# A change to a kernel

A Trainium2 kernel in Tile. Each change is traced through the code before it is run; then its result is given, and at the end why.

## The inputs

From the reference program:

~~~python
D_MODEL = 2048
BATCH = 1
SEQ = 512
DEPTH = 2
N_MIXERS = 2
N_ATTN_LAYERS = (DEPTH + 1) // 2
N_RWKV_LAYERS = DEPTH // 2
N_VRES_LAYERS = max(N_RWKV_LAYERS - 1, 0)
DA_HEAD_DIM = 128
DA_VALUE_DIM = 2 * DA_HEAD_DIM
DA_HEADS = D_MODEL // DA_VALUE_DIM
DA_WIDTH = DA_HEADS * DA_VALUE_DIM
DA_IN_COLS = 4 * DA_WIDTH
ROPE_THETA = 10000.0
Q_BLOCK = 128
RW_HEAD_DIM = 64
RW_HEADS = D_MODEL // RW_HEAD_DIM
RW_WIDTH = RW_HEADS * RW_HEAD_DIM
DECAY_RANK = max(32, int(round(1.8 * D_MODEL ** 0.5 / 32)) * 32)
ICLR_RANK = max(32, int(round(1.8 * D_MODEL ** 0.5 / 32)) * 32)
VRES_RANK = max(32, int(round(1.3 * D_MODEL ** 0.5 / 32)) * 32)
RW_IN_COLS = 4 * RW_WIDTH + DECAY_RANK + ICLR_RANK
RW_SPLITS = [RW_WIDTH, 2 * RW_WIDTH, 3 * RW_WIDTH, 4 * RW_WIDTH, 4 * RW_WIDTH + DECAY_RANK]
GN_EPS = 64e-5
NORM_EPS = 1e-6
kernel_name = "hybrid_diffattn_rwkv7_interleaved"
F32 = jnp.float32
~~~

The reference program's inputs, by name, type and shape:

~~~text
x: float32 [1, 512, 2048]
positions: int32 [1, 512]
norm_w: float32 [2, 2048]
da_w_in: float32 [1, 2048, 8192]
da_q_gain: float32 [1, 128]
da_k_gain: float32 [1, 128]
da_lam_q1: float32 [1, 128]
da_lam_k1: float32 [1, 128]
da_lam_q2: float32 [1, 128]
da_lam_k2: float32 [1, 128]
da_subln_w: float32 [1, 256]
da_w_out: float32 [1, 2048, 2048]
rw_w_in: float32 [1, 2048, 8384]
rw_mu: float32 [1, 8384]
rw_w0: float32 [1, 2048]
rw_decay_up: float32 [1, 96, 2048]
rw_a0: float32 [1, 2048]
rw_iclr_up: float32 [1, 96, 2048]
rw_k_k: float32 [1, 2048]
rw_k_a: float32 [1, 2048]
rw_r_k: float32 [1, 32, 64]
rw_gn_w: float32 [1, 2048]
rw_gn_b: float32 [1, 2048]
rw_w_out: float32 [1, 2048, 2048]
rw_vres_down: float32 [0, 2048, 64]
rw_vres_mu: float32 [0, 64]
rw_v0: float32 [0, 2048]
rw_vres_up: float32 [0, 64, 2048]
~~~

## The kernel

This version passes the check below. Parts that the changes do not touch are left out, as marked.

~~~python
import math
from contextlib import ExitStack
import numpy as np
import concourse.bacc as _bacc
import concourse.bass as bass
import concourse.tile as tile
from concourse import mybir
from concourse._compat import with_exitstack
from concourse.bass_utils import run_bass_kernel_spmd
from concourse.masks import make_identity
F32 = mybir.dt.float32
F32R = mybir.dt.float32r
# ... lines 13 to 19 left out
P = 128
D = 2048
T = 512
KT = D // P
NT = T // P
NH = 8
# ... lines 26 to 52 left out
def load_w(g, raw, part, k0, ks, queue=None):
    w, c = part
    with g.tc.issue_after(g.last) if g.last and not queue else ExitStack():
        ld = (queue or g.nc.sync).dma_start(out=raw[:, ks.start : ks.stop], in_=w[c][:, k0 + ks.start : k0 + ks.stop])
    g.last = ld.ins if g.last and not queue else g.last
    return ld.ins
def add_w(g, raw, part, k0):
    w, c = part
    return g.nc.gpsimd.dma_start(out=raw[:], in_=w[c][:, k0 : k0 + KG], accum_op=ALU.add).ins
@urgent
def split_w(g, parts, kg, cols, k0, raw=None, fine=False, turn=None):
    nc = g.nc
    if raw is None:
        raw = g.wraw.tile([P, kg, cols], F32, name="wraw", tag="wraw")
        if turn:
            g.fetch(k0, kg)
        load_w(g, raw, parts, k0, slice(0, kg))
    hi = g.wh.tile([P, kg, cols], F32R, name="wh", tag="wh")
    lo = g.wl.tile([P, kg, cols], F32R, name="wl", tag="wl")
    for ks in [slice(k, k + 1) for k in range(kg)] if fine else [slice(0, kg)]:
        k = k0 + ks.start
# ... lines 74 to 91 left out
class Chain:
    def __init__(self, g, steps, delay=0):
        self.steps, self.wait = steps, delay
        g.chains.append(self)
    def step(self, g):
        with g.tc.high_priority(offset=SCAN):
            self.wait = next(self.steps, None)
        for on, done in enumerate((g.state, g.copied)):
            if done and g.later and g.later[0][0] == on:
                with g.tc.issue_after(done.ins):
# ... lines 102 to 117 left out
def unit_tok(g, aH, aL, parts, cols, npp=NT, more=None, late=True, turn=None, behind=None):
# ... lines 119 to 121 left out
    KG = 1024 // cols
    m = None
    for k0 in range(0, KT, KG):
        raw, fine = g.first.pop(0) if g.first else (None, False)
        wh, wl = split_w(g, parts, KG, cols, k0, raw, fine, turn)
        by_k = fine or more and late and k0 + KG == KT
        order = [(k, t) for k in range(KG) for t in range(NT)] if by_k else \
                [(k, t) for t in range(NT) for k in range(KG)]
        for i, (k, t) in enumerate(order):
            if more and i in (0, 2, 4):
                more(k0 + (k + 1 + i % 4 // 2 if by_k else KG + i // 2), m)
            kk = k0 + k
            s = slice(t * P, (t + 1) * P)
            with g.tc.issue_after(behind) if behind and not m else ExitStack():
                m = mm3(nc, pts[t][:, :cols], aH[kk][:, s], aL[kk][:, s], wh[:, k, :], wl[:, k, :],
                        kk == 0, kk == KT - 1, g)
    return pts
def rope_tables(g, aps):
# ... lines 140 to 143 left out
    rows = g.work.tile([P, 4, P], F32, name="ropein", tag="a", bufs=1)
# ... lines 145 to 148 left out
    inv = rows[:, 2, 0:64]
# ... lines 150 to 167 left out
    for i, nm in enumerate(("da_q_gain", "da_k_gain")):
        gn = rows[:, i]
# ... lines 170 to 176 left out
def lambda_full(g, aps):
# ... lines 178 to 180 left out
    for i in (1, 2):
# ... lines 182 to 186 left out
        nc.vector.reduce_sum(s[:], a[:], AX.X)
        nc.scalar.activation(s[:], s[:], AF.Exp)
        e.append(s)
# ... lines 190 to 192 left out
def copy_out(g, dst, ps):
    with g.tc.high_priority(offset=AHEAD):
        for d, p in zip(dst, ps):
            m = g.nc.scalar.copy(d, p[:])
    return m.ins
def head_qk(g, t1s, sq, ts):
    nc, w = g.nc, g.work
    n, at = len(ts), slice(ts[0], ts[-1] + 1)
    ss = g.small.tile([P, n, 4], F32, name="ss", tag="ss")
    rr = g.small.tile([P, n, 4], F32, name="rr", tag="rr")
    for i, t in enumerate(ts):
# ... lines 204 to 213 left out
        nc.vector.reduce_sum(ss[:, i, :], squares[:].rearrange("p (c d) -> p c d", c=4), AX.X)
# ... lines 215 to 240 left out
def head_vg(g, h, vg, G):
    nc, w = g.nc, g.work
    V = w.tile([P, NT, 256], F32R, name="V", tag="V", bufs=1)
    VL = w.tile([P, NT, 256], F32R, name="VL", tag="VL", bufs=1)
# ... lines 245 to 252 left out
    g.gated = ta.ins, gd.ins
    return V, VL, G
def attention(g, h, qkT, qkL, sq, V, VL, G, gap, rows=None, keys=()):
    nc, w = g.nc, g.work
    last, due = [], []
    blocks = [Ctx() for _ in range(NT)]
    def scores(t):
        b, N = blocks[t], (t + 1) * P
# ... lines 261 to 264 left out
        for c in range(2):
            s = g.ps.tile([P, 512], F32, name="sc", tag="pa", bufs=2)
            ts = slice(t * P, (t + 1) * P)
            mm3(nc, s[:, :N], qkT[:, c, ts], qkL[:, c, ts], qkT[:, 2 + c, 0:N], qkL[:, 2 + c, 0:N], True, True)
            nc.vector.tensor_tensor_reduce(
                out=s[:, :N], in0=s[:, :N], in1=g.mask[:, (NT - 1 - t) * P :], scale=1.0, scalar=NEG,
# ... lines 271 to 274 left out
            nc.scalar.activation(p_[:, :N], s[:, :N], AF.Exp, bias=nb[:, c : c + 1],
                                 scale=sq[:, t, c : c + 1], accum_out=sm[:, c : c + 1])
            pr.append(p_)
# ... lines 278 to 282 left out
        nc.vector.scalar_tensor_tensor(b.a[:, :N], pr[1][:, :N], rho[:], pr[0][:, :N], ALU.mult, ALU.add)
    def turn(t):
        b, N = blocks[t], (t + 1) * P
# ... lines 286 to 288 left out
        b.at = w.tile([P, 512], F32R, name="at", tag="at", bufs=1)
        b.al = w.tile([P, 512], F32R, name="al", tag="al", bufs=1)
        nc.scalar.copy(b.at[:, :N], pt[:, :N])
        nc.vector.tensor_sub(b.al[:, :N], pt[:, :N], b.at[:, :N].bitcast(F32))
# ... lines 293 to 309 left out
    def turn_y(t):
# ... lines 311 to 315 left out
        if rows is None:
            if h == NH - 2:
                if t == 0:
                    last.append(w.tile([P, NT, 2, 2, P], F32R, name="yT", tag="sA2", bufs=1))
                hi, lo = last[0][:, t, 0], last[0][:, t, 1]
# ... lines 321 to 329 left out
            due.append((1, ts, lo))
# ... lines 331 to 333 left out
        if t == 0:
            last.extend([[g.hp.tile([P, T], F32R, name=n, tag=n) for n in ("hH", "hL")] for _ in range(2)])
        for c, (hh, hl) in enumerate(last):
# ... lines 337 to 362 left out
    if rows is not None:
        rows += last
# ... lines 365 to 371 left out
def split_rows(g, src, tags, bufs, n=KT, late=KT, behind=()):
    out = []
    for k in range(n):
        yr = g.work.tile([P, T], F32, name="yr", tag=tags[k % len(tags)], bufs=bufs)
        g.nc.sync.dma_start(out=yr[:], in_=src[k * P : (k + 1) * P, :])
        with ExitStack() as after:
            for ins in behind if k >= late else ():
                after.enter_context(g.tc.issue_after(ins))
            out.append(split_row(g, yr[:]))
    return out
NH4 = 8
KG = 2
def input_sums(g, pairs, late):
    nc, w = g.nc, g.work
    if not late:
# ... lines 387 to 397 left out
        g.sums = {"S1": parts("sA", "sA2"), "S2": parts("sB", "sB2"),
                  "S4": parts("dd0H", "dd0L", "dd1H", "dd1L", "sC2"),
                  "S3": [(g.hH[k][:, 256:512], g.hL[k][:, 256:512]) for k in range(NH4)]}
    def put(nm, k, o, scale=1.0):
        hi, lo = g.sums[nm][k]
# ... lines 403 to 410 left out
    for k in range(NH4):
        (a, b), (c, d) = [(pairs[k][:, i, 0:256], pairs[k][:, i, 256:512]) for i in range(2)]
        if late:
            with g.tc.high_priority(offset=SCAN if k < 2 else 0):
                put("S3", k, a, norm(k))
# ... lines 416 to 418 left out
        put("S1", k, d)
        mixed(d, a, minus[:, k : k + 1], ALU.add)
        put("S2", k, d)
        nc.vector.scalar_tensor_tensor(c, c, norm(k + NH4), d, ALU.mult, ALU.add)
        put("S4", k, c)
        nc.vector.tensor_sub(a, a, b)
def first_tiles(g, aps, h):
    g.Ts = [g.work.tile([P, KG, 512], F32, name="T" + "abcd"[i], tag="T" + "abcd"[i], bufs=1) for i in range(NH4 // KG)]
    for i, t in enumerate(g.Ts):
        load_w(g, t, qk_cols(aps, h), i * KG, slice(0, KG))
def take(g, acc, ps, op=ALU.add, of=None):
    with g.tc.high_priority(offset=SCAN):
        for a, p, o in zip(acc, ps, of or acc):
            g.nc.vector.tensor_tensor(out=a, in0=o, in1=p[:], op=op)
def unit_head(g, aps, h, t1s, sq, turned):
    nc = g.nc
    c1, c2 = qk_cols(aps, h), vg_cols(aps, h)
    acc1 = g.work.tile([P, 2, 512], F32, name="acc1", tag="acc1", bufs=1)
    acc = [None, None, acc1[:, 0], acc1[:, 1]]
    q = [t[:] for t in t1s]
    N = NH4 // KG
    last = h == NH - 1
    def pair():
        return [g.pp.tile([P, 512], F32, name="pp", tag="pp") for _ in range(2)]
    def load(i, k0, parts):
        pool, tag, bufs = (g.work, "Te", 1) if i == N - 1 else (g.wraw, "wraw", 3)
        raw = pool.tile([P, KG, 512], F32, name="wraw", tag=tag, bufs=bufs)
        g.loaded = load_w(g, raw, parts, k0 + i * KG, slice(0, KG))
        return raw
    def split(raw):
        return split_w(g, None, KG, 512, 0, raw)
    def block(k0, t0):
        return lambda k, t: [x[k0 + k][:, t0 + t * P : t0 + (t + 1) * P] for x in (g.hH, g.hL)]
    def form(nm, i):
        return lambda k, t: [x[:, t * P : (t + 1) * P] for x in g.sums[nm][i * KG + k]]
    def products(out, lhs, raw, start=False, end=False):
        wt = split(raw)
        for t in range(2):
            first = start
            for lo in range(2):
                for k in range(KG):
                    for x in lhs(k, t)[: 2 - lo]:
                        m = nc.tensor.matmul(out[t][:], x, wt[lo][:, k, :], start=first, stop=end and lo == 1 and k == KG - 1,
# ... lines 462 to 464 left out
    def all_groups(out, lhs, raw, start=False, end=False, then=None, also=None):
        added = None
        for i in range(N):
            r = raw(i)
            products(out, lhs(i), r, start and i == 0, end and i == N - 1)
            adds = [(r, then, i)] if then else []
            if also:
                adds += [(also[n], (c2, 0), n) for n in ((0,), (), (), (1, 2, 3))[i]]
            for x, k0, n in adds:
                with g.tc.issue_after(added) if added else ExitStack():
                    added = add_w(g, x, k0[0], k0[1] + n * KG)
    def s4(out, keep, start=False, end=False):
        def raw(i):
            keep.append(load(i, NH4, c2))
            if last and i == 0:
                g.reloaded = g.loaded
            return keep[-1]
        all_groups(out, lambda i: form("S4", i), raw, start, end, None if last else (c2, 0))
    chained = lambda i: g.Ts[i]
    y = pair()
    all_groups(y, lambda i: block(NH4 + i * KG, 0), lambda i: load(i, NH4, c1), True, True)
    copy_out(g, q[:2], y)
    y = pair()
    all_groups(y, lambda i: block(i * KG, 0), chained, True, False, (c2, 0))
    take(g, q[:2], y)
    X = pair()
    all_groups(X, lambda i: form("S1", i), chained, True, last, (c2, NH4))
    copy_out(g, acc[2:], X)
    b22 = []
    if last:
        b22 += [load(i, NH4, c2) for i in range(N)]
    else:
        s4(X, b22, end=True)
        G, acc[:2] = gates(g)
        copy_out(g, acc[:2], X)
    all_groups(y, lambda i: form("S2", i), chained, then=(c1, NH4), also=last and b22)
    if last:
        G, acc[:2] = gates(g)
    take(g, acc[:2], y, ALU.subtract, acc[2:] if last else None)
    def square():
        X = pair()
        all_groups(X, lambda i: block(NH4 + i * KG, 256), chained, True, True)
        return X
    def third():
        for i in range(N):
            products(y, form("S3", i), b22[i], end=i == N - 1)
        take(g, acc[2:], y, ALU.subtract)
    head_qk(g, t1s, sq, [0, 1])
    if last:
        copy_out(g, q[2:], square())
        third()
        take(g, q[2:], y)
        head_qk(g, t1s, sq, [2, 3])
        turned()
        X = pair()
        s4(X, [], True, True)
        take(g, acc[:2], X)
        return head_vg(g, h, acc, G)
    turned()
    third()
    copy_out(g, q[2:], y)
    values = head_vg(g, h, acc, G)
    X = square()
    first_tiles(g, aps, h + 1)
    take(g, q[2:], X)
    head_qk(g, t1s, sq, [2, 3])
    return values
class Rows:
    def __init__(self, pairs, i):
        self.pairs, self.i = pairs, i
    def __getitem__(self, k):
# ... lines 536 to 544 stand in the diff
                    nc.vector.tensor_add(r[:, k], *(x[:].bitcast(F32) for x in src[k0 + k]))
        else:
            with g.tc.issue_after(g.begun):
                nc.gpsimd.dma_start(out=r, in_=src[k0 * P : (k0 + KG) * P, :].rearrange("(k p) t -> p k t", p=P))
    (a, b), (c, d) = [(r[:, :, 0:256], r[:, :, 256:512]) for r in rows]
    out = {}
    for nm, o, x, y, op in (("S1", d, b, d, ALU.subtract), ("S3", b, a, b, ALU.subtract),
                            ("S2", d, d, a, ALU.subtract), ("S4", c, c, d, ALU.add)):
        with g.tc.issue_after(g.rowsplit):
            nc.vector.tensor_tensor(out=o, in0=x, in1=y, op=op)
        tags = homes[i][nm]
        n = KG if len(tags) < 2 * KG else 1
        if len(tags) == 1:
            pool, t, m = tags[0]
            both = pool.tile([P, 2, n, 256], F32R, name="f" + nm, tag=t, bufs=m)
            at = [both[:, 0], both[:, 1]]
        else:
            at = [pool.tile([P, n, 256], F32R, name="f" + nm, tag=t, bufs=m)[:] for pool, t, m in tags]
        out[nm] = []
        for x in range(KG // n):
            hi, lo, v = at[2 * x], at[2 * x + 1], o[:, x * n : (x + 1) * n]
            nc.scalar.copy(hi, v)
# ... lines 567 to 573 stand in the diff
            for t in range(2):
                aH, aL = lhs(k, t)
                mm3(nc, out[t][:], aH, aL, wt[0][:, k, :], wt[1][:, k, :], first and k == 0, end and k == KG - 1,
                    g, True)
    def block(k0, t0):
        return lambda k, t: [x[:, t0 + t * P : t0 + (t + 1) * P] for x in rows[k0 + k]]
    def prod(out, i, form, raw, first=False, end=False):
# ... lines 581 to 592 stand in the diff
    def take(nm, ps, op=ALU.add):
# ... lines 594 to 633 stand in the diff
    take("22", X, ALU.subtract)
    done("22")
    take("21", X)
    for i in range(N):
        if i == last and begin:
            begin(g.m)
        prod(z, i, "22", Ts[i], i == 0, i == last)
    take("21", z)
    done("21")
def loader(g, w, homes):
    homes = list(homes)
    def load(k0, c):
        homes.append(homes.pop(0))
        pool, tag, bufs = homes[-1]
        raw = pool.tile([P, KG, 512], F32, name="wraw", tag=tag, bufs=bufs)
        load_w(g, raw, (w, c), k0, slice(0, KG))
        return raw
    return load
def flat(t):
    n = "abc"[: len(t.shape) - 1]
    n = " ".join(n)
    return t[:].rearrange(f"p {n} -> p ({n})").rearrange("p (k c) -> p k c", k=KG)
def layer0(g, aps):
    nc, tc = g.nc, g.tc
    lx = ExitStack()
    g.lc = lx.enter_context(tc.tile_pool(name="lc0", bufs=1))
    with ExitStack() as cx:
        g.work = cx.enter_context(tc.tile_pool(name="work", bufs=2))
        t1_tile = lambda: g.work.tile([P, 512], F32, name="t1", tag="t1", bufs=4)
        pairs = [g.work.tile([P, 2, T], F32, name="pair", tag=tag, bufs=1)
                 for tag in ("acc1", "G", "V", "VL", "Ta", "Tb", "Tc", "Td")]
        xT = [p[:, i] for i in range(2) for p in pairs]
        ss = g.const.tile([P, NT], F32, name="ss0")
        def load_x(k, n):
            for k in range(k, k + n):
                with tc.issue_after(g.last) if g.last else ExitStack():
                    g.last = nc.sync.dma_start(out=xT[k], in_=aps["xT"][:, k]).ins
        def load_first(k0, ks, queue=None):
            return load_w(g, g.first[k0 // 2][0], qk_cols(aps, 0), k0, ks, queue)
# ... lines 673 to 678 left out
        with tc.high_priority(offset=AHEAD):
            g.first += [(g.wraw.tile([P, 2, 512], F32, name="wraw", tag="wraw"), i == 0) for i in range(3)]
# ... lines 681 to 684 left out
            g.last = load_w(g, g.first[0][0], qk_cols(aps, 0), 0, slice(0, 1), nc.sync)
            warmed = warm_up(10)
            on = g.small.tile([P, 1], F32, name="on", tag="so")
# ... lines 688 to 699 left out
        def turn(n, a, d):
            for k in range(len(g.hH), len(g.hH) + n):
                with tc.high_priority(offset=AHEAD), tc.issue_after(a), tc.issue_after(d):
                    g.made.append(make_h(g, xT[k], k))
        qk0 = unit_tok(g, g.hH, g.hL, qk_cols(aps, 0), 512, turn=turn, behind=warmed)
        g.last = None
# ... lines 706 to 721 left out
        nc.vector.reduce_sum(ss[:], sc[:], AX.X)
# ... lines 723 to 740 left out
        before = None
        for h in range(NH):
# ... lines 743 to 755 left out
            else:
# ... lines 757 to 759 left out
                input_sums(g, pairs, False)
# ... lines 761 to 767 left out
                input_sums(g, pairs, True)
# ... lines 769 to 774 left out
        rows = []
        for k in range(KT - 2):
            rows.append([g.hp.tile([P, T], F32R, name=n, tag=n) for n in ("hH", "hL")])
            for x, d in zip(rows[k], g.ys):
                with tc.issue_after(g.reloaded):
                    loaded = nc.sync.dma_start(out=x[:].bitcast(F32), in_=d[k * P : (k + 1) * P, :]).ins
        ch = Chain(g, attention(g, h, *before, 20, rows, rest), 16)
        def all_rows(n, _):
            if n >= KT - 1:
                ch.finish(g)
        yH, yL = Rows(rows, 0), Rows(rows, 1)
        g.ssx = g.const.tile([P, NT, 4], F32, name="ssx")
        g.hH, g.hL, xs = [], [], []
        def new_x(cb):
# ... lines 789 to 792 left out
            xs.append(xq)
# ... lines 794 to 800 left out
        sums = []
        one = lambda *tags: [(g.const if t[:2] == "dd" else g.work, t, {"t1": 4, "th": 2, "gs": 2}.get(t, 1))
                             for t in tags]
        homes = ({"S1": one("dd0H", "dd0L"), "S2": one("VL"), "S4": one("t1", "t1"), "S3": one("t1", "t1")},
                 {"S1": one("Td"), "S2": one("sA2"), "S4": one("acc1"), "S3": one("Ta")},
                 {"S1": one("at", "al"), "S2": one("sC2"), "S4": one("dd1H", "dd1L"),
                  "S3": one("Tc")})
        def all_sums(n, _):
            if n >= 4 * len(sums) + 2 and len(sums) < NS // KG:
                frow = g.work.tile([P, 2, KG, 512], F32, name="frow", tag=("qkT", "qkL")[len(sums) % 2],
                                   bufs=1)
                sums.append(sum_forms(g, rows, len(sums), [frow[:, i] for i in range(2)], homes))
# ... lines 813 to 820 left out
        acc = {nm: [xq[c][:, 2 * t + i, :] for i in range(2)] for nm, (t, c) in PLACES.items()}
        def done(nm):
# ... lines 823 to 825 left out
        def banks(i):
            if i < 2:
                return [g.pp.tile([P, 512], F32, name="pp", tag="pp") for _ in range(2)]
            return [g.ps.tile([P, 512], F32, name="z", tag="pa", bufs=2) for _ in range(2)]
        T2 = g.work.tile([P, KG, 512], F32, name="T2", tag="Tb", bufs=1)
        load = loader(g, aps["da_w_out"], ((g.wraw, "wraw", 3), (g.work, "V", 1), (g.wraw, "wraw", 3),
                                              (g.work, "G", 1), (g.wraw, "wraw", 3)))
# ... lines 833 to 836 left out
        def normalise(half):
            with tc.high_priority(offset=SOLVE if half.start else 0):
                nc.vector.reduce_sum(ss[:, half], g.ssx[:, half], AX.X)
# ... lines 840 to 844 left out
        def more_h(n, m):
            for k in range(len(g.hH), min(n, KT)):
# ... lines 847 to 853 left out
                with tc.high_priority(offset=AHEAD):
                    make_h(g, ps[:], KT + k)
        def half_h(k, half, m, bank=(g.ps, "pa", 2)):
# ... lines 857 to 865 left out
            for i in range(2):
                with tc.high_priority(offset=AHEAD if half else SOLVE):
                    make_h(g, ps[:, 256 * i : 256 * i + 256], KT + k + i, k + i, half)
        def begin(m):
# ... lines 870 to 875 left out
        seven(g, aps["da_w_out"], load, rows, sums, 2, 3, acc, [flat(g.C), flat(g.S), T2], banks, done, begin)
# ... lines 877 to 879 left out
        def products(k, wt, s, m):
            for c in range(2):
                wh, wl = [x[:, k % 4, c * RK : (c + 1) * RK] for x in wt]
                m = mm3(nc, pts[c][:RK, s], wh, wl, g.hH[k][:, s], g.hL[k][:, s],
                        k == 0 and s.start == 0, k == KT - 1, g, True)
            return m
        m, wts = g.m, []
        turns = [(k, half) for half in range(2) for k in range(0, KT // 2, 2)]
        for i, (k, half) in enumerate(turns):
            if 0 < i < len(turns) - 1:
                half_h(*turns[i + 1], m)
            elif i:
                more_h(KT // 2 + 1, m)
            if half == 0 and k % 4 == 0:
                wts.append(split_w(g, lora, 4, 2 * RK, k))
            for kk in (k, k + 1):
                m = products(kk, wts[kk // 4], slice(256 * half, 256 * half + 256), m)
        for k in range(KT // 2, KT):
            if k % 4 == 0:
                wts.append(split_w(g, lora, 4, 2 * RK, k))
# ... lines 900 to 902 left out
        for i in range(2):
# ... lines 904 to 906 left out
            g.dwda.append(split_act(g, m[:RK, :], g.const, f"dd{i}"))
    lx.close()
def make_h(g, ps, col, k=None, half=None):
    nc = g.nc
    if not half:
        g.hH.append(g.hp.tile([P, T], F32R, name="hH", tag="hH"))
        g.hL.append(g.hp.tile([P, T], F32R, name="hL", tag="hL"))
# ... lines 914 to 919 left out
def split_act(g, src, pool, tag):
    nc = g.nc
    hh = pool.tile(list(src.shape), F32R, name="sH" + tag, tag=tag + "H", bufs=1)
    hl = pool.tile(list(src.shape), F32R, name="sL" + tag, tag=tag + "L", bufs=1)
    nc.scalar.copy(hh[:], src)
    nc.vector.tensor_sub(hl[:], src, hh[:].bitcast(F32))
    return hh, hl
def unit_chan(g, parts, cols, step=P, more=None, behind=(0, None), pts=None):
# ... lines 928 to 930 left out
    KG = 8 if cols == P else 4
    m = None
    for k0 in range(0, KT, KG):
        wh, wl = split_w(g, parts, KG, cols, k0)
        for k, c in [(k, c) for k in range(KG) for c in range(n)]:
            s = slice(c * step, (c + 1) * step)
            kk = k0 + k
            if more and c == 0:
                more(kk + 2, m)
            m = mm3(nc, pts[c][:step, :], wh[:, k, s], wl[:, k, s], g.hH[kk][:], g.hL[kk][:],
                    kk == 0, kk == KT - 1, g)
# ... lines 942 to 945 left out
def shift_mix(g, ps, rows, mu, omu, tag, bufs=2):
    nc, w = g.nc, g.work
    o_ = w.tile([P, T], F32, name="mix" + tag, tag=tag, bufs=bufs)
    nc.scalar.activation(o_[:rows, :], ps[:rows, :], AF.Copy, scale=omu)
    nc.vector.scalar_tensor_tensor(o_[:rows, 1:], ps[:rows, 0 : T - 1], mu, o_[:rows, 1:], ALU.mult, ALU.add)
    return o_
C = 64
NC_ = T // C
HALF = 32
# ... lines 955 to 958 left out
def rwkv_consts(g, aps):
# ... lines 960 to 969 left out
    with g.tc.issue_after(g.gated[1]):
# ... lines 971 to 986 left out
def rwkv_masks(g):
# ... lines 988 to 991 left out
    g.TT = [c.tile([P, NC_, 2, C], F32, name=f"TT{i}") for i in range(2)]
    for TT in g.TT:
        nc.gpsimd.memset(TT[:], 0.0)
    g.hdec = c.tile([P, 1], F32, name="hdec")
    nc.gpsimd.memset(g.hdec[:], -0.5 * DECAY)
    bones = g.work.tile([P, P], F32, name="bones", tag="X", bufs=1)
# ... lines 998 to 1012 left out
def stage1(g, j, k, up):
# ... lines 1014 to 1018 left out
    for i, nm in enumerate(("hw0", "ha0")):
# ... lines 1020 to 1024 left out
        th.append(o)
# ... lines 1026 to 1029 left out
    p.E = w.tile([P, NC_, C + 1], F32, name="E", tag="E", bufs=1)
    p.gam = g.small.tile([P, NC_], F32, name="gam", tag="gam", bufs=3)
    p.AR = w.tile([P, NC_, 2, C], F32, name="AR", tag="AR", bufs=3)
    p.BK = w.tile([P, NC_, 2, C], F32, name="BK", tag="BK", bufs=1)
# ... lines 1034 to 1039 left out
    def exponentials():
        nc.scalar.activation(p.E[:, :, 0], m[:], AF.Exp, scale=-1.0)
        nc.scalar.activation(p.E[:, :, 1:], l[:], AF.Exp)
        nc.scalar.activation(l[:], l[:], AF.Exp, scale=-1.0)
        nc.scalar.activation(p.f[:], tha[:], AF.Identity, bias=col("omka"), scale=col("hka"))
    def queries():
        nc.vector.tensor_mul(p.f[:], p.f[:], k[:])
        nc.vector.scalar_tensor_tensor(p.AR[:, :, 0, :], ch(k[:]), col("nkk"), p.E[:, :, 0:C], ALU.mult, ALU.mult)
        nc.vector.tensor_mul(l[:], ch(k[:]), l[:])
    def scales():
        for i in range(2):
            nc.scalar.activation(p.BK[:, :, i, :], ch(tha[:]), AF.Identity, bias=col(f"bk_b{i}"),
                                 scale=col(f"bk_s{i}"))
    def keys():
        nc.vector.tensor_mul(p.BK[:], p.BK[:], l[:, :, None, :].to_broadcast([P, NC_, 2, C]))
        p.k2 = w.tile([P, T], F32, name="k2", tag="k2", bufs=1)
        nc.scalar.activation(p.k2[:], k[:], AF.Square, scale=col("kk"))
# ... lines 1057 to 1060 left out
def stage2(g, j, r, p):
# ... lines 1062 to 1065 left out
    with g.tc.high_priority(offset=2 * SOLVE if 0 < j <= LAG else 0):
        nc.vector.tensor_mul(p.AR[:, :, 1, :], r[:].rearrange("p (c t) -> p c t", c=NC_), p.E[:, :, 1:])
    nc.vector.scalar_tensor_tensor(r[:], r[:], col("hrk"), p.f[:], ALU.mult, ALU.mult)
    p.rf = r
def gram(g, j, p, before):
    nc, w, BK = g.nc, g.work, p.BK
    ps = g.ps.tile([P, 512], F32, name="pt", tag="pa", bufs=1)
    for t in range(NT):
        nc.tensor.matmul(ps[t * 32 : t * 32 + 32, :P], g.ones[:, C - 16 : C + 16].bitcast(F32),
                         p.k2[:, t * P : (t + 1) * P], start=True, stop=True, tile_position=(0, t * 32))
    ss = w.tile([P, P], F32, name="ssl", tag="ssl", bufs=1)
    with g.tc.high_priority(offset=SOLVE):
# ... lines 1078 to 1082 left out
    p.G = w.tile([P, NC_, 2, 2, C], F32, name="G1", tag="G1", bufs=2)
    p.BKT = w.tile([P, NC_, P], F32, name="BKT", tag="BKT", bufs=2)
    halves = []
    for c0, tag in ((0, "pb"), (4, "pc")):
        gp = [g.ps.tile([P, 512], F32, name="gp", tag=tag, bufs=2) for _ in range(2)]
        halves.append((c0, gp))
        for i in range(4):
            for h, r_ in ((0, slice(0, C)), (1, slice(C, P))):
                m = nc.tensor.matmul(gp[h][:, i * P : (i + 1) * P], BK[r_, c0 + i, :, :], p.AR[r_, c0 + i, :, :],
# ... lines 1092 to 1098 left out
    with g.tc.high_priority(offset=SOLVE if j == D // P - 1 else 0):
# ... lines 1100 to 1112 left out
def turn_keys(g, p, c0):
    nc = g.nc
    ps = g.ps.tile([P, 512], F32, name="pt", tag="pb", bufs=2)
    for i in range(4):
        nc.tensor.transpose(ps[:, i * P : (i + 1) * P], p.BK[:, c0 + i].rearrange("p s t -> p (s t)"), g.ident[:])
    nc.scalar.copy(p.BKT[:, c0 : c0 + 4], ps[:].rearrange("p (c k) -> p c k", c=4))
@ahead(SOLVE)
def t_solve(g, j, p, split):
    nc, w = g.nc, g.work
    NQ = HALF // NG
    LT = w.tile([P, HALF + 1, HALF], F32, name="LT", tag="LT", bufs=1)
    Tm = w.tile([P, NQ, HALF], F32, name="Tm", tag="Tm", bufs=1)
    tmp = w.tile([P, NQ * HALF], F32, name="tmpl", tag="tmpl", bufs=1)
    for i in range(NG):
        ld = nc.gpsimd.dma_start(out=LT[i * 32 : i * 32 + 32], in_=g.ltd[j % 2].rearrange("b h c s t -> (b h c) s t"))
    n2 = LT[:, HALF, :]
    nc.vector.tensor_scalar(n2, n2, 1e-24, None, ALU.max)
    nc.vector.reciprocal(n2, n2)
    nc.gpsimd.memset(Tm[:], 0.0)
    tf = Tm[:].rearrange("p q t -> p (q t)")
    for i in range(NG):
        nc.gpsimd.memset(tf[i * 32 : i * 32 + 32, i :: HALF + NG], 1.0)
    def steps(a, b):
        for i in range(a, b):
            n, s = HALF - 1 - i, i // NG + 1
            tt = tmp[:, : n * s].rearrange("p (a b) -> p a b", a=s)
            nc.vector.scalar_tensor_tensor(tt, LT[:, i : i + 1, i + 1 :].to_broadcast([P, s, n]), n2[:, i : i + 1],
                                           Tm[:, 0:s, i : i + 1].to_broadcast([P, s, n]), ALU.mult, ALU.mult)
            nc.vector.tensor_add(Tm[:, 0:s, i + 1 :], Tm[:, 0:s, i + 1 :], tt)
    def parts():
        for a, b in zip(PARTS, PARTS[1:]):
            with g.tc.high_priority(offset=SOLVE), g.tc.issue_after(g.state.ins) if a and split else ExitStack():
                steps(a, b)
                if b == HALF - 1:
                    g.solved = nc.vector.tensor_mul(Tm[:], Tm[:], n2[:, None, :].to_broadcast([P, NQ, HALF])).ins
                    nc.sync.dma_start(out=g.td[j % 2].rearrange("q l t -> l q t"), in_=Tm[:])
# ... lines 1149 to 1155 left out
def t_combine(g, j, p, lead):
    nc, w, TT = g.nc, g.work, g.TT[j % 2]
    for h in range(2):
        for half in range(2):
            o, l0 = half * HALF, half * 16 + h * NC_
            g.blocks = nc.sync.dma_start(
                out=TT[h * C + o : h * C + o + HALF, :, h, o : o + HALF],
                in_=g.td[j % 2].rearrange("q (g l) t -> (q g) l t", g=NG)[:, l0 : l0 + NC_, :]).ins
    T1 = w.tile([P, NC_, HALF], F32, name="T1", tag="T1", bufs=1)
    X = w.tile([P, NC_, HALF], F32, name="X", tag="X", bufs=1)
    px = g.ps.tile([P, 512], F32, name="px", tag="pd", bufs=1)
    yield lead
    for h in range(2):
        r_ = slice(h * C, h * C + C)
        with g.tc.issue_after(g.centred) if g.centred else ExitStack():
            nc.vector.transpose(T1[r_], TT[r_, :, h, 0:HALF])
    yield GAP_T
    N = NC_ * HALF
    blocks = [(h, h * C, slice(h * C, h * C + HALF), slice(h * C + HALF, h * C + C)) for h in range(2)]
    for c in range(NC_):
        for h, b0, lo, hi in blocks:
            nc.tensor.matmul(px[hi, c * HALF : (c + 1) * HALF], p.G[lo, c, 0, h, HALF:C], T1[lo, c, :],
                             start=True, stop=True, tile_position=(b0, b0 + HALF))
    for _, _, _, hi in blocks:
        g.lower = nc.scalar.copy(X[hi], px[hi, :N].rearrange("p (c s) -> p c s", c=NC_)).ins
# ... lines 1181 to 1185 left out
    for c in range(NC_):
        for h, b0, lo, hi in blocks:
            nc.tensor.matmul(px[lo, N + c * HALF : N + (c + 1) * HALF], X[hi, c, :], TT[hi, c, h, HALF:C],
                             start=True, stop=True, tile_position=(b0 + HALF, b0))
    for h, b0, lo, _ in blocks:
        nc.scalar.copy(TT[lo, :, h, HALF:C], px[lo, N:].rearrange("p (c s) -> p c s", c=NC_))
    yield GAP_T
def stage_v(g, j, p, vps):
    nc, w = g.nc, g.work
    col = lambda n: g.prm[n][:, j : j + 1]
    ps = g.ps.tile([P, 512], F32, name="pt", tag="pd", bufs=1)
    sum_channels(g, ps[:], g.ones[:], p.rfs)
    v = shift_mix(g, vps, P, *mus(g, 2, j), "v", 1)
    p.y = w.tile([P, T], F32, name="y", tag="y", bufs=4)
    with g.tc.high_priority(offset=2 * SOLVE if 0 < j <= LAG else 0):
        nc.vector.tensor_mul(p.y[:], ps[:], v[:])
    nc.scalar.activation(p.y[:], p.y[:], AF.Identity, bias=col("hgb"))
    p.v = v
def turn_values(g, p):
    nc, w, v = g.nc, g.work, p.v
    p.VS = w.tile([P, NC_, 2, C], F32, name="VS", tag="VS", bufs=2)
    ps = g.ps.tile([P, 512], F32, name="pt", tag="pd", bufs=1)
    for t in range(NT):
        nc.tensor.transpose(ps[:, t * P : (t + 1) * P], v[:, t * P : (t + 1) * P], g.ident[:])
    pv = ps[:].rearrange("p (t h n) -> p t h n", t=NT, h=2)
    for h in range(2):
        for par in range(2):
            nc.scalar.copy(p.VS[(1 - h) * C : (2 - h) * C, par : NC_ : 2, h, :], pv[par * C : par * C + C, :, h, :])
def gate(g, j, gps, tag="v", later=None):
    nc, w = g.nc, g.work
    gt = shift_mix(g, gps, P, *mus(g, 3, j), tag, 1)
    th = w.tile([P, T], F32, name="thg", tag="thg", bufs=1)
    nc.scalar.activation(th[:], gt[:], AF.Tanh, scale=0.5)
    def weighted():
        with g.tc.issue_after(g.solved) if later else ExitStack():
# ... lines 1221 to 1230 stand in the diff
    def steps():
        yield from t_combine(g, j, p, lead)
        yield from scan_pair(g, j, p, gap, gap_s, dict(others))
    p.chain = Chain(g, steps(), delay)
    return p.chain
def scan_pair(g, j, p, gap, gap_s, others):
    nc, w, VS = g.nc, g.work, p.VS
    both = lambda ap: ap.rearrange("p h n -> p (h n)")
    p.SA = w.tile([P, NC_ - 1, C], F32, name="SA", tag="SA", bufs=1)
    for h, r_ in HEADS:
        g.begun = nc.gpsimd.memset(VS[r_, 0, h, :], 0.0).ins
    for c in range(NC_):
        sm = g.ps.tile([P, 512], F32, name="sm", tag="pa", bufs=1)
        nc.tensor.matmul(sm[:, 0:P], both(p.G[:, c, 0]), both(VS[:, c]), start=True, stop=True)
        rhs = w.tile([P, C], F32, name="rhs", tag="rhs", bufs=2)
        for h, r_ in HEADS:
            nc.scalar.copy(rhs[r_, :], sm[r_, h * C : h * C + C])
        if c:
            for h, r_ in HEADS:
                nc.gpsimd.tensor_copy(p.SA[r_, c - 1, :], VS[r_, c, h, :])
        if 0 < c < NC_ - 1:
            Sg = w.tile([P, C], F32, name="Sg", tag="Sg", bufs=2)
            nc.gpsimd.tensor_scalar(Sg[:], p.SA[:, c - 1, :], p.gam[:, c : c + 1], None, ALU.mult)
        yield gap
        nc.tensor.matmul(sm[:, P : P + C], both(g.TT[j % 2][:, c]), rhs[:], start=True, stop=True)
        for h, r_ in HEADS:
            g.copied = nc.scalar.copy(VS[r_, c, h, :], sm[r_, P : P + C])
# ... lines 1258 to 1261 left out
        nc.tensor.matmul(sm[:, o : o + P], p.BKT[:, c, :], both(VS[:, c]), start=True, stop=True)
# ... lines 1263 to 1286 left out
def centre(g, p):
    nc, w, Y = g.nc, g.work, p.Y
    s1 = g.small.tile([P, NT, 2], F32, name="s1", tag="s1", bufs=3)
    p.yc = w.tile([P, 2 * NT, C], F32, name="yc", tag="yc", bufs=1)
    for h in range(2):
        yg = Y[h][:, : NT * C].rearrange("p (t n) -> p t n", t=NT)
        nc.vector.reduce_sum(s1[:, :, h], yg, AX.X)
        nc.vector.tensor_scalar(s1[:, :, h], s1[:, :, h], 1.0 / C, None, ALU.mult)
        c = nc.vector.tensor_sub(p.yc[:, h::2, :], yg, s1[:, :, h : h + 1].to_broadcast([P, NT, C]))
    g.centred = c.ins
def group_norm(g, j, p):
    p.chain.finish(g)
    nc, w, yc = g.nc, g.work, p.yc
    NG = 2 * NT
    sq = w.tile([P, NG, C], F32, name="ysq", tag="ysq", bufs=1)
    nc.scalar.activation(sq[:], yc[:], AF.Square)
    var = g.small.tile([P, NG], F32, name="var", tag="var", bufs=3)
    nc.vector.reduce_sum(var[:], sq[:], AX.X)
# ... lines 1305 to 1307 left out
    nc.vector.tensor_mul(yc[:], yc[:], rs[:, :, None].to_broadcast([P, NG, C]))
def finish_y(g, j, p, bank=("pd", 1)):
    nc, yc = g.nc, p.yc
    ps = g.ps.tile([P, 512], F32, name="pt", tag=bank[0], bufs=bank[1])
    for t in range(NT):
        nc.tensor.transpose(ps[:, t * P : (t + 1) * P], yc[:, 2 * t : 2 * t + 2, :].rearrange("p h n -> p (h n)"),
                            g.ident[:])
    nc.vector.scalar_tensor_tensor(p.y[:], ps[:], g.prm["hgw"][:, j : j + 1], p.y[:], ALU.mult, ALU.add)
def layer1(g, aps):
    nc, tc = g.nc, g.tc
    with ExitStack() as cx:
        g.lc = cx.enter_context(tc.tile_pool(name="lc1", bufs=1))
        g.work = cx.enter_context(tc.tile_pool(name="work1", bufs=2))
        rwkv_masks(g)
        w = g.work
        pairs = []
        def proj(i, j, **k):
            return unit_chan(g, (aps["rw_w_in"], i * KT + j), P, **k)[0]
        def begin(j):
            c0 = j * P
            u = g.wraw.tile([RK, 2, P], F32, name="upw", tag="wraw")
# ... lines 1329 to 1331 left out
            pairs.append(stage1(g, j, shift_mix(g, proj(1, j), P, *mus(g, 1, j), "k", 1), up))
# ... lines 1333 to 1337 left out
        def weigh():
            for i, weighted in weights:
                gated(g, i, pairs[i], weighted())
            weights.clear()
        begin(0)
        r = receptances(0)
        for j in range(D // P):
            p = pairs[j]
            if j:
                others = [(0, lambda p=p: turn_keys(g, p, 0)), (1, lambda p=p: turn_keys(g, p, 4)),
                          (2, lambda p=p: turn_values(g, p))]
                if j > LAG + 1:
                    others[0] = (0, lambda p=p, i=j - 2: (turn_keys(g, p, 0), finish_y(g, i, pairs[i])))
                elif j > 1:
                    others.append((3, lambda i=j - 2: finish_y(g, i, pairs[i])))
# ... lines 1353 to 1357 left out
                chain(g, j - 1, pairs[j - 1], 5, *gaps, others, leads.get(j, GAP_D - GAP_T)).step(g)
            stage2(g, j, r, p)
            normed = j > LAG + 1 and pairs[j - 2].chain.wait is None
            if normed:
                group_norm(g, j - 2, pairs[j - 2])
            def behind(m, j=j, p=p, normed=normed):
                if j > 1:
                    pairs[j - 2].chain.finish(g)
                with tc.issue_after(m.ins):
                    gram(g, j, p, j > LAG + 1 and pairs[j - 1].chain)
                with tc.issue_after(g.lower) if normed else ExitStack():
                    p.rfs = split_act(g, p.rf[:], w, "x")
                mask_gram(g, p, 0)
                loaded = t_solve(g, j, p, LAG < j < D // P - 1)
                with tc.issue_after(loaded):
                    mask_gram(g, p, 1)
                if j > 1 and not normed:
                    group_norm(g, j - 2, pairs[j - 2])
            stage_v(g, j, p, proj(2, j, behind=(18, behind)))
            if j == 0:
                turn_keys(g, p, 0)
                turn_keys(g, p, 4)
                turn_values(g, p)
            if j == 1:
                first = gate_of(0, "g0")
            if j + 1 < D // P:
                begin(j + 1)
            if j > LAG:
                weights.append((j - LAG, gate(g, j - LAG, proj(3, j - LAG), later=True)))
            if j + 1 < D // P:
                r = receptances(j + 1)
            weigh()
            if j == LAG:
                gated(g, 0, pairs[0], first)
        chain(g, j, p, 24, 5, 5, lead=24)
        gps = proj(3, j - 1)
        group_norm(g, j - 1, pairs[j - 1])
        gts = [gate(g, j - 1, gps)]
# ... lines 1396 to 1402 stand in the diff
            if n >= 4 and len(rows) == KT - 2:
                rows.append(split_row(g, gts[0][:]))
# ... lines 1405 to 1425 stand in the diff
            pts = unit_tok(g, yH, yL, (aps["rw_w_out"], cb), 512, 2, more=(all_rows, all_sums)[cb],
                           late=cb == 0)
            for t in range(NT):
                if not cb:
                    xr = w.tile([P, 512], F32, name="xr1", tag=("r", "k", "th0", "th1")[t], bufs=1)
                elif t % 2 == 0:
                    xr = wide = w.tile([P, 2, 512], F32, name="xr1", tag="AR", bufs=3)
                xr = wide[:, t % 2, :] if cb else xr
                with tc.issue_after(g.blocks):
                    nc.sync.dma_start(out=xr[:], in_=g.xd[t * P : (t + 1) * P, cs])
                nc.vector.tensor_add(xr[:], xr[:], pts[t][:])
                nc.scalar.dma_start(out=aps["out"][t * P : (t + 1) * P, cs], in_=xr[:])
        acc = {}
        for nm in ("11", "21", "22", "12"):
            t, c = PLACES[nm]
            a = w.tile([P, 2, 512], F32, name="acc", tag="AR", bufs=3)
            nc.sync.dma_start(out=a[:], in_=g.xd[t * 256 : t * 256 + 256, 1024 + c * 512 : 1536 + c * 512].rearrange(
                "(t p) c -> p t c", p=P))
            acc[nm] = [a[:, i, :] for i in range(2)]
        def done(nm):
            t, c = PLACES[nm]
            for i, a in enumerate(acc[nm]):
                r0 = (2 * t + i) * P
                nc.scalar.dma_start(out=aps["out"][r0 : r0 + P, 1024 + c * 512 : 1536 + c * 512], in_=a)
        def banks(i):
# ... lines 1451 to 1460 stand in the diff
    g.nc, g.tc = nc, tc
    g.last, g.first, g.centred = None, [], None
    g.chains, g.later, g.state, g.copied = [], [], None, None
    g.const = ctx.enter_context(tc.tile_pool(name="const", bufs=1))
    g.hp = ctx.enter_context(tc.tile_pool(name="hp", bufs=16))
    g.wraw = ctx.enter_context(tc.tile_pool(name="wrawp", bufs=3))
    g.wh = ctx.enter_context(tc.tile_pool(name="whp", bufs=2))
    g.wl = ctx.enter_context(tc.tile_pool(name="wlp", bufs=2))
    g.small = ctx.enter_context(tc.tile_pool(name="small", bufs=2))
    dr = ctx.enter_context(tc.tile_pool(name="dr", bufs=1, space=DRAM))
    g.ys = [dr.tile([D - 256, T], F32, name=f"ys{i}") for i in range(2)]
    g.yd2 = dr.tile([D, T], F32, name="yd2")
    g.xd = aps["x1"] if "x1" in aps else dr.tile([T, D], F32, name="xd")
    g.ltd = dr.tile([2, 2, 2, NC_, HALF + 1, HALF], F32, name="ltd")
    g.td = dr.tile([2, HALF // NG, P, HALF], F32, name="td")
    g.ident = g.const.tile([P, P], F32, name="ident")
    make_identity(nc, g.ident)
    for n, layer in ((4, layer0), (2, layer1)):
        with tc.tile_pool(name="pp", bufs=n, space=PSUM) as g.pp, \
                tc.tile_pool(name="ps", bufs=1, space=PSUM) as g.ps:
            layer(g, aps)
_INS = ["x", "positions", "norm_w", "da_w_in", "da_q_gain", "da_k_gain", "da_lam_q1", "da_lam_k1", "da_lam_q2",
        "da_lam_k2", "da_subln_w", "da_w_out", "rw_w_in", "rw_decay_up", "rw_iclr_up", "rw_w_out"]
_COLS = ["rw_w0", "rw_a0", "rw_k_k", "rw_k_a", "rw_r_k", "rw_gn_w", "rw_gn_b"]
def blocks(w, n):
    return np.ascontiguousarray(w.reshape(KT, P, -1, n).transpose(2, 1, 0, 3))
def columns(x, n=P):
    return np.ascontiguousarray(x.reshape(-1, n).T)
def kernel(**inputs):
    nc = _bacc.Bacc("TRN2", target_bir_lowering=False, num_devices=1, dynamic_dma_scratch_size=2048)
    arrays, aps = {}, {}
# ... lines 1492 to 1494 left out
    given["xT"] = np.ascontiguousarray(given["x"][0].T.reshape(KT, P, T).transpose(1, 0, 2))
# ... lines 1496 to 1502 left out
    for n in ("da_w_out", "rw_w_out"):
        given[n] = blocks(given[n][0], 512)
    for n, a in given.items():
        arrays[f"in_{n}_dram"] = a
        aps[n] = nc.dram_tensor(f"in_{n}_dram", a.shape, mybir.dt.from_np(a.dtype), kind="ExternalInput").ap()
    aps["out"] = nc.dram_tensor("out_0_dram", (T, D), F32, kind="ExternalOutput").ap()
# ... lines 1509 to 1512 left out
~~~

## The check

Each version is built for the chip and then run in the instruction-level simulator with its race detector on. The run must end, and the outputs must be finite and agree with the reference within bounds. A version can fail by a data race, a semaphore race, a deadlock, NaN or inf, wrong values, a read of memory that it has not written, or a refusal by the build. The simulator fills memory that was never written with NaN and refuses most reads of bytes that still belong to an earlier tile. Tile gives a tile its slot at its first write; tiles of one tag take their slots in the order in which the code first writes them, while other ready work may be reordered; a deadlock over slots is found when the kernel is built. The race detector takes semaphore waits and drains, with what follows from them, as order. Queue order serves between TensorE's matmuls and transposes, except in the row-tile case below; on another engine it does not order a compute instruction's write after an earlier compute instruction's read, whatever the distance. It also counts as data races, when nothing orders them, two engines on one PSUM bank and 32-partition quadrant, reads included; two matmuls from different row tiles of one tiling mode into one bank and quadrant; and two Pool instructions in which different Q7 cores both read or both write the same 16 partitions, the cores being counted from each operand's start partition. A wait on an engine's compute instruction covers its earlier compute instructions. Most reads of SBUF or PSUM bytes last written under another tensor's name are refused, padding included.

## Change 1, to the kernel above

~~~diff
--- before.py
+++ after.py
@@ -536,9 +536,9 @@
         return self.pairs[k][self.i]
 NS = 6
 PLACES = {"11": (0, 0), "12": (0, 1), "21": (1, 0), "22": (1, 1)}
-def sum_forms(g, src, i, rows, homes):
-    nc = g.nc
-    for r, k0 in zip(rows, (i * KG, NS + i * KG)):
+def sum_forms(g, src, i, rows, homes, ns=NS):
+    nc = g.nc
+    for r, k0 in zip(rows, (i * KG, ns + i * KG)):
         if isinstance(src, list):
             for k in range(KG):
                 with g.tc.issue_after(g.rowsplit):
@@ -567,7 +567,7 @@
             nc.vector.tensor_sub(lo, v, hi.bitcast(F32))
             out[nm] += [(hi[:, k], lo[:, k]) for k in range(n)]
     return out
-def seven(g, w, load, rows, sums, c1, c2, acc, Ts, banks, done, begin=None):
+def seven(g, w, load, rows, sums, c1, c2, acc, Ts, banks, done, begin=None, ns=NS):
     nc = g.nc
     def products(out, lhs, wt, first, end):
         for k in range(KG):
@@ -581,12 +581,12 @@
         wt = split_w(g, None, KG, 512, 0, raw)
         if form in PLACES:
             t, kb = PLACES[form]
-            lhs = block(kb * NS + i * KG, t * 256)
+            lhs = block(kb * ns + i * KG, t * 256)
         else:
             lhs = lambda k, t: [x[:, t * P : (t + 1) * P] for x in sums[i][form][k]]
         products(out, lhs, wt, first, end)
     def plain(i, c, *outs):
-        k0 = 2 * NS + i * KG
+        k0 = 2 * ns + i * KG
         wt = split_w(g, None, KG, 512, 0, load(k0, c))
         for out, t0, first, end in outs:
             products(out, block(k0, t0), wt, first, end)
@@ -594,40 +594,46 @@
         with g.tc.high_priority(offset=SCAN):
             for t in range(2):
                 nc.vector.tensor_tensor(out=acc[nm][t], in0=acc[nm][t], in1=ps[t][:], op=op)
-    N = NS // KG
+    N = ns // KG
     last = N - 1
-    X, y, z = banks(0), banks(1), banks(2)
+    whole = 2 * ns == KT
+    X, y, z = banks(0), banks(1), None if whole else banks(2)
     for i in range(N):
         load_w(g, Ts[i], (w, c1), i * KG, slice(0, KG))
         prod(X, i, "11", Ts[i], i == 0, i == last)
         add_w(g, Ts[i], (w, c2), i * KG)
     take("11", X)
     for i in range(N):
-        prod(y, i, "12", load(NS + i * KG, c1), i == 0)
-    plain(0, c1, (y, 0, False, False), (z, 256, True, False))
-    plain(1, c1, (y, 0, False, True), (z, 256, False, True))
+        prod(y, i, "12", load(ns + i * KG, c1), i == 0, whole and i == last)
+    if not whole:
+        plain(0, c1, (y, 0, False, False), (z, 256, True, False))
+        plain(1, c1, (y, 0, False, True), (z, 256, False, True))
     take("11", y)
     done("11")
-    take("21", z)
-    y, z = banks(1), banks(2)
+    if not whole:
+        take("21", z)
+    y, z = banks(1), None if whole else banks(2)
     for i in range(N):
         prod(y, i, "S1", Ts[i], i == 0, i == last)
-        add_w(g, Ts[i], (w, c2), NS + i * KG)
+        add_w(g, Ts[i], (w, c2), ns + i * KG)
     take("22", y)
-    plain(0, c2, (z, 256, True, False), (y, 0, False, False))
+    if not whole:
+        plain(0, c2, (z, 256, True, False), (y, 0, False, False))
     for i in range(N):
         prod(X, i, "S2", Ts[i], end=i == last)
-        add_w(g, Ts[i], (w, c1), NS + i * KG)
+        add_w(g, Ts[i], (w, c1), ns + i * KG)
     take("12", X, ALU.subtract)
     b22 = []
     for i in range(N):
-        b22.append(load(NS + i * KG, c2)[:])
-        prod(y, i, "S4", b22[i])
+        b22.append(load(ns + i * KG, c2)[:])
+        prod(y, i, "S4", b22[i], end=whole and i == last)
         add_w(g, b22[i], (w, c2), i * KG)
-    plain(1, c2, (z, 256, False, True), (y, 0, False, True))
+    if not whole:
+        plain(1, c2, (z, 256, False, True), (y, 0, False, True))
     take("12", y)
     done("12")
-    take("22", z)
+    if not whole:
+        take("22", z)
     z = banks(2)
     for i in range(N):
         prod(X, i, "S3", b22[i], end=i == last)
@@ -1221,10 +1227,8 @@
             nc.vector.scalar_tensor_tensor(gt[:], th[:], 1.0, gt[:], ALU.add, ALU.mult)
         return gt
     return weighted if later else weighted()
-def gated(g, j, p, gt, last=False):
+def gated(g, j, p, gt):
     g.nc.vector.tensor_mul(gt[:], gt[:], p.y[:])
-    if last:
-        return
     g.nc.gpsimd.dma_start(out=g.yd2[j * P : (j + 1) * P, :], in_=gt[:])
 HEADS = ((0, slice(0, C)), (1, slice(C, P)))
 def chain(g, j, p, delay, gap, gap_s, others=(), lead=GAP_D - GAP_T):
@@ -1396,7 +1400,7 @@
         def last_but_one(m):
             with tc.issue_after(m.ins):
                 finish_y(g, j - 1, pairs[j - 1], ("pc", 2))
-                gated(g, j - 1, pairs[j - 1], gts[0], True)
+                gated(g, j - 1, pairs[j - 1], gts[0])
         gts.append(gate(g, j, proj(3, j, behind=(15, last_but_one)), "E"))
         rows = split_rows(g, g.yd2, ("r", "k", "th0", "th1", "l", "f", "xH", "xL"), 1, j - 1)
         def all_rows(n, _):
@@ -1405,21 +1409,22 @@
             if n >= KT - 2 and len(rows) == KT - 1:
                 group_norm(g, j, p)
                 finish_y(g, j, p)
-                gated(g, j, p, gts[1], True)
+                gated(g, j, p, gts[1])
                 rows.append(split_row(g, gts[1][:]))
         sums = []
         one = lambda *tags: [(w, t, {"BKT": 2, "VS": 2, "y": 4}.get(t, 1)) for t in tags]
         homes = ({"S1": one("BKT"), "S2": one("BKT"), "S4": one("l", "f"), "S3": one("y", "y")},
                  {"S1": one("VS"), "S2": one("VS"), "S4": one("xH", "xL"), "S3": one("y", "y")},
-                 {"S1": one("th0", "th1"), "S2": one("r", "k"), "S4": one("E", "thg"), "S3": one("yc", "v")})
+                 {"S1": one("th0", "th1"), "S2": one("r", "k"), "S4": one("E", "thg"), "S3": one("yc", "v")},
+                 {"S1": one("n0"), "S2": one("n1"), "S4": one("X", "T1", "Tm", "n2"), "S3": one("g0", "k2")})
         def all_sums(n, _):
-            if n >= 4 * len(sums) + 2 and len(sums) < NS // KG:
+            if n >= 4 * len(sums) + 2 and len(sums) < KT // (2 * KG):
                 if sums:
                     both = w.tile([P, 2, KG, 512], F32, name="frow", tag="G1", bufs=2)
                     frow = [both[:, i] for i in range(2)]
                 else:
                     frow = [w.tile([P, KG, 512], F32, name="frow", tag=t, bufs=1)[:] for t in ("LT", "BK")]
-                sums.append(sum_forms(g, g.yd2, len(sums), frow, homes))
+                sums.append(sum_forms(g, g.yd2, len(sums), frow, homes, KT // 2))
         yH, yL = Rows(rows, 0), Rows(rows, 1)
         for cb in range(2):
             cs = slice(cb * 512, (cb + 1) * 512)
@@ -1451,10 +1456,10 @@
             if i == 0:
                 return [g.pp.tile([P, 512], F32, name="pp", tag="pp") for _ in range(2)]
             return [g.ps.tile([P, 512], F32, name="pt", tag=("pb", "pc")[i - 1], bufs=2) for _ in range(2)]
-        Ts = [flat(x) for x in g.TT] + [w.tile([P, KG, 512], F32, name="T2", tag="BK", bufs=1)]
+        Ts = [flat(x) for x in g.TT] + [w.tile([P, KG, 512], F32, name="T2", tag=t, bufs=n) for t, n in (("BK", 1), ("BKT", 2))]
         load = loader(g, aps["rw_w_out"], ((g.wraw, "wraw", 3), (w, "G1", 2), (g.wraw, "wraw", 3), (w, "LT", 1),
                                               (g.wraw, "wraw", 3), (w, "G1", 2)))
-        seven(g, aps["rw_w_out"], load, rows, sums, 2, 3, acc, Ts, banks, done)
+        seven(g, aps["rw_w_out"], load, rows, sums, 2, 3, acc, Ts, banks, done, ns=KT // 2)
 @with_exitstack
 def body(ctx, tc, nc, aps):
     g = Ctx()
~~~

### Trace

1. The hunks in order.
- `sum_forms` gains `ns=NS`; the second row block starts at `ns + i * KG`.
- `seven` gains `ns=NS`. `block(kb * ns + ...)`, `plain`'s `2 * ns` and the `add_w` and `load` offsets follow it.
- With `whole = 2 * ns == KT`, all four `plain` calls, two `take`s of `z` and the first two `banks(2)` allocations drop out. `end=whole and i == last` closes the "12" and "S4" chains.
- `gated` loses `last`, so row blocks 14 and 15 also go to `g.yd2` by DMA.
- Layer 1's `homes` gains a fourth dict over the tags n0, n1, X, T1, Tm, n2, g0, k2.
- `all_sums` makes `KT // (2 * KG)` = 4 forms and passes 8.
- `Ts` gains a fourth tile: `T2` under tag BKT with `bufs=2`, beside the one under BK.
- Layer 1 calls `seven(..., ns=KT // 2)`. Layer 0 keeps ns = 6.

2. Layer 0. There ns = 6, so `whole` is 12 == 16, false. `y` ends by `plain(1, ...)`, `z` is allocated as before, and `end=whole and i == last` is False, the old default. `Ts` has three entries and N = 3. Its behaviour is unchanged.

3. Algebra and indices for ns = 8, where N = 4 and last = 3. "11" uses rows 0..7, tokens 0..255, with weight rows 0..7. "12" has t = 0, kb = 1, so `block(8 + 2i, 0)` covers rows 8..15, with `load(8 + 2i, c1)`. "22" at the end uses rows 8..15 at token 256, and the "S" forms use pairs (k, 8 + k). All sixteen rows are covered, so the `plain` remainder is empty. `rows` must have 16 entries: `split_rows` gives 14, and `all_rows` appends 14 and 15. The index question closes.

4. Open accumulations. Was any matmul chain relying on a removed `plain` for its stop? In "12", y was stopped by `plain(1, c1, ...)`; now `whole and i == last` stops it at i = 3. In "S4", y likewise. `z` as None is touched only under `if not whole`, and `z = banks(2)` comes back before its last use. Nothing reads an unset `z`.

5. Do the forms read rows 14 and 15 from DRAM before they are written? `sum_forms` with i = 3 reads `src[k0 * P : (k0 + KG) * P]` with k0 = 6 and then 14. Blocks 14 and 15 are written by `gated`, called in `last_but_one` and in `all_rows` (cb = 0). `all_sums` runs in cb = 1, later in the code. `g.yd2` is a Tile DRAM tile, so read-after-write is tracked. The Trainium skill says that such a DMA must wait for the first one's completion semaphore, and Tile emits that wait. `gts[1]` is read by both the DMA and `split_row`, two reads. Closed.

6. Does `all_sums` reach a fourth form? It needs n >= 4 * 3 + 2 = 14. In `unit_tok` with cols 512, KG is 2; at k0 = 12 with by_k false (late is False), i = 0 gives n = 12 + 2 = 14. The fourth form is made at that trip. `frow` for i = 1, 2, 3 goes to G1 with two slots: the third G1 user waits for the forms of i = 1, whose readers precede it. No cycle there.

7. Sizes of the fourth home. S1 and S2 have one tag each, so each tile is [P, 2, 2, 256], 4096 bytes, in n0 and n1. S4 has four tags = 2 * KG, so n = 1 and each tile is 1024 bytes: X, T1 [P, 8, 32] and Tm already hold 1024. S3's tiles are 2048 bytes each in g0 and k2, and k2 is [P, 512] F32. Whether n0, n1 and n2 exist in the lines left out, and at what size, cannot be seen; if all are new, the growth is 9216 bytes. The full SBUF total cannot be formed. This stays a possibility of a space refusal, not a finding.

8. Loader homes in layer 1. Loads 1 to 4 ("12") take wraw, G1, wraw, LT; loads 5 to 8 (b22) take wraw, G1, wraw, G1. The b22 tiles hold two of wraw's three slots and both G1 slots until "S3" and "22". The earlier G1 load was consumed in "12". No later load asks for them. Closed.

9. The new `T2` under BKT. The tag has two slots of 4096 bytes, and `T2` [P, 2, 512] is 4096, so it fits. Are both slots free at its first write? `homes[0]` reads `{"S1": one("BKT"), "S2": one("BKT"), ...}`. For i = 0 each has `len(tags) == 1`, so `both = pool.tile([P, 2, n, 256], ...)` is written once for S1 and once for S2, in `all_sums`, earlier in the code than `seven`. The two BKT slots therefore hold `sums[0]["S1"]` and `sums[0]["S2"]`. The tile() call takes no slot; the first write does: `load_w(g, Ts[i], (w, c1), i * KG, ...)` at i = 3.

10. Who frees a slot? `sums[0]["S1"]` is last read by `prod(y, 0, "S1", Ts[0], ...)`, and `sums[0]["S2"]` by `prod(X, 0, "S2", Ts[0])`. Both stand after the first loop. The trips of that loop: i = 0 uses `g.TT[0]`, i = 1 `g.TT[1]`, i = 2 the BK tile (BK was released once sums[0]'s `frow` was consumed), and i = 3 the BKT tile, which waits for a slot.

11. Could the scheduler put the "S1" product ahead of the i = 3 load? `prod(y, 0, "S1", ...)` calls `split_w`, which first writes a `wh` and a `wl` tile, tags with two slots. Tiles of one tag are first written in code order, so the `wh` of `prod(X, 3, "11", Ts[3])` must be written before the `wh` of "S1". That write splits `Ts[3]`, so it needs the load. The load needs the BKT slot, the slot needs the "S1" product, and the product needs its `wh` tile behind the blocked one. The ring closes regardless of priorities. In the old kernel `Ts` had three members, none under BKT, so this cycle did not exist.

12. Could another BKT slot exist? Both `one` and the new tile say bufs 2 for BKT. The pipeline's own `p.BKT` tiles are finished before `seven` and only precede the forms. Two slots, two live forms, one new claimant.

13. Weighing. The slot cycle over BKT holds on every schedule, and Tile finds it while building. The SBUF growth from n0, n1 and n2 is a lesser, unresolved chance of a space refusal in the same build. Arithmetic, PSUM chains and DRAM order closed. The forecast is that the build will report a deadlock over the slots of tag BKT, at the first write of the fourth `Ts` tile.

Verdict before the run: it deadlocks (chance of passing: 3 in 100).

### Result

The version deadlocked.

~~~text
DeadlockException: Deadlock detected!
Tile T2_21226 (needed by I-21285, InstDMACopy from kernel.py::56) is waiting for a slot of tag 'BKT' of pool 'work1' (bufs=2); all of that tag's slots are held by fS1_20883, fS2_20892.
Tile wraw_21580 (needed by I-21581, InstDMACopy from kernel.py::56) is waiting for a slot of tag 'G1' of pool 'work1' (bufs=2); all of that tag's slots are held by wraw_21323, wraw_21542.
Tile wraw_21561 (needed by I-21562, InstDMACopy from kernel.py::56) is waiting for a slot of tag 'wraw' (without tag= or offset=, a tile's tag is its name) of pool 'wrawp' (bufs=3); all of that tag's slots are held by wraw_21305, wraw_21341, wraw_21523.
Tile acc_21223 (needed by I-21224, InstDMACopy from kernel.py::1447) is waiting for a slot of tag 'AR' of pool 'work1' (bufs=3); all of that tag's slots are held by acc_21217, acc_21219, acc_21221.
If the tiles on a line above must be live at the same time, raise bufs= for their tag or give some of them another tag.
  line 1514, in kernel: with tile.TileContext(nc) as tc:
~~~

## Trying a fix

Steps 9 to 11 found it: T2_21226 is the fourth `Ts` tile, and fS1_20883 and fS2_20892 are the first form's BKT tiles. One must live elsewhere; the `dd0H` and `dd0L` slots, likely idle after the last `begin(j)`, need no new space.

~~~diff
--- before.py
+++ after.py
@@ -1413,6 +1413,7 @@
                 rows.append(split_row(g, gts[1][:]))
         sums = []
-        one = lambda *tags: [(w, t, {"BKT": 2, "VS": 2, "y": 4}.get(t, 1)) for t in tags]
-        homes = ({"S1": one("BKT"), "S2": one("BKT"), "S4": one("l", "f"), "S3": one("y", "y")},
+        one = lambda *tags: [(g.const if t[:2] == "dd" else w, t, {"BKT": 2, "VS": 2, "y": 4}.get(t, 1))
+                             for t in tags]
+        homes = ({"S1": one("dd0H", "dd0L"), "S2": one("BKT"), "S4": one("l", "f"), "S3": one("y", "y")},
                  {"S1": one("VS"), "S2": one("VS"), "S4": one("xH", "xL"), "S3": one("y", "y")},
                  {"S1": one("th0", "th1"), "S2": one("r", "k"), "S4": one("E", "thg"), "S3": one("yc", "v")},
~~~

The first form's S1 pair, 2048 bytes a tile, fits `dd0H` and `dd0L`, as in layer 0. BKT then holds one form, so the fourth `Ts` tile takes the slot of a finished `p.BKT`. The waits on G1, wraw and AR should clear once the first loop proceeds. The patch adds no bytes; the 9216 bytes that n0, n1 and n2 may add remain the main risk, with any race hidden behind the deadlock. Passing is likelier than not. Chance of passing: 74 in 100.

The patched version passed the check.

The run confirms that one BKT slot freed of a form ends the deadlock, and that the waits on G1, wraw and AR fall with it; the patched version was not run on a chip. That the `dd0H` and `dd0L` slots are idle by then rests on left-out lines; the try calls it only likely, and the pass bears it out. The patch cures the fault, adds no order beyond the reused slots' release, and keeps all of the change.

## Why change 1 failed

The rule that decides is Tile's slot order, which the check states: a tile takes its slot at its first write, and the tiles of one tag are first written in code order. A slot whose last reader stands behind the waiting write in another tag's order can therefore not be freed. Before the change, `Ts` had three members, none under BKT, so both forms could keep their slots until "S1" and "S2" were done.

On a chip. The build stops while the instructions are being ordered, so no program exists and nothing reaches a chip.

The trace in hindsight. The forecast was right, and steps 9 to 11 decided it. Step 6 is wrong on when the fourth form is made: `more` is also called at i = 4, where `KG + i // 2` is 4, so n reaches 14 already at k0 = 10, one trip before k0 = 12. The form is made all the same, and the forecast does not rest on it.

Step 8 puts the release of the `b22` tiles too late: their last readers are the "S3" products, and the closing "22" products read `Ts`. Step 7 left open whether n0, n1 and n2 are new tags, on left-out lines. The patched version keeps that fourth home and passes, so the doubt about space is settled, as are the chain ends of step 4 and the reads of `g.yd2` in step 5.

To carry over. When a new tile borrows a tag, list the holders of that tag's slots at its first write. At least one slot must come free through readers that do not themselves wait for that write, whether through data or through the order of another tag's first writes. Then ask the same of every later tile of the tag that must wait for the new tile's slot.
